# A change to a kernel

A Trainium2 kernel in raw Bass. Each change is traced through the code before it is run; then its result is given, and at the end why.

## The inputs

From the reference program:

~~~python
D_MODEL = 1024
BATCH = 1
SEQ = 512
DEPTH = 1
DEC_BATCH = 8
DEC_SEQ = 16
PAST_LEN = 512
CHUNK = 64
N_MEM = 256
EPS = 1e-6
GDN_HEADS = 4
GDN_DK = 128
GDN_DV = 128
GDN_CONV = 4
GDN_QK = GDN_HEADS * GDN_DK
GDN_V = GDN_HEADS * GDN_DV
GDN_CONV_DIM = 2 * GDN_QK + GDN_V
SC_DIM = 256
SC_GROUPS = 4
SC_CONV = 3
SB_HEADS = 4
SB_DH = 64
SB_W = SB_HEADS * SB_DH
SB_BLOCK = 128
D_MIX = GDN_V + SC_DIM + SB_W
IN_SIZES = (GDN_QK, GDN_QK, GDN_V, GDN_V, GDN_HEADS, GDN_HEADS,
            SC_DIM, SC_DIM, SC_DIM, SB_W, SB_W, SB_W)
D_IN = 2 * GDN_QK + 2 * GDN_V + 2 * GDN_HEADS + 3 * SC_DIM + 3 * SB_W
MEM_HEADS = 4
MEM_DH = 128
MEM_W = MEM_HEADS * MEM_DH
D_FF = 2816
FFN_CONV = 3
kernel_name = "hybrid_streaming_encoder_step"
F32 = jnp.float32
~~~

The reference program's inputs, by name, type and shape:

~~~text
x_prompt: float32 [1, 512, 1024]
x_sample: float32 [8, 16, 1024]
mem_prompt: float32 [1, 256, 1024]
state_gdn: float32 [1, 8, 4, 128, 128]
cache_gdn_conv: float32 [1, 8, 3, 1536]
cache_sc_conv: float32 [1, 8, 2, 256]
cache_sb_k: float32 [1, 8, 512, 4, 64]
cache_sb_v: float32 [1, 8, 512, 4, 64]
cache_mem_k: float32 [1, 8, 256, 4, 128]
cache_mem_v: float32 [1, 8, 256, 4, 128]
cache_ffn_conv: float32 [1, 8, 2, 2816]
norm_mix_g: float32 [1, 1024]
w_in: float32 [1, 1024, 3592]
gdn_conv_w: float32 [1, 4, 1536]
gdn_A_log: float32 [1, 4]
gdn_dt_bias: float32 [1, 4]
gdn_norm_g: float32 [1, 128]
sc_conv_w: float32 [1, 3, 256]
sc_norm_g: float32 [1, 256]
sb_norm_g: float32 [1, 256]
w_mix_out: float32 [1, 1024, 1024]
norm_mem_g: float32 [1, 1024]
mem_in_norm_g: float32 [1, 1024]
w_mq: float32 [1, 1024, 512]
w_mk: float32 [1, 1024, 512]
w_mv: float32 [1, 1024, 512]
mq_norm_g: float32 [1, 128]
mk_norm_g: float32 [1, 128]
w_mo: float32 [1, 512, 1024]
norm_ffn_g: float32 [1, 1024]
w_gate: float32 [1, 1024, 2816]
w_up: float32 [1, 1024, 2816]
ffn_conv_w: float32 [1, 3, 2816]
w_down: float32 [1, 2816, 1024]
~~~

## The kernel

This version passes the check below. Parts that the changes do not touch are left out, as marked.

~~~python
import concourse.bass as bass
from concourse import mybir
from contextlib import ExitStack
import math
F32 = mybir.dt.float32
F32R = mybir.dt.float32r
ALU = mybir.AluOpType
ACT = mybir.ActivationFunctionType
AX = mybir.AxisListType
P = 128
D_MODEL, SEQ, DEC_BATCH, DEC_SEQ, PAST_LEN = 1024, 512, 8, 16, 512
KD = D_MODEL // P
TOK = SEQ + DEC_BATCH * DEC_SEQ
PT = SEQ // P
NT = TOK // P
HALF = TOK // 2
# ... lines 17 to 22 left out
FT = D_FF // P
# ... lines 24 to 26 left out
PAD = 3
RMAX = 14.0
RING = 6
BLK = 2048
LEVELS = 7
# ... lines 32 to 44 left out
ARENA = 16512
R0 = ARENA
R1 = R0 + NT * D_MODEL * 4
R2 = R1 + 2 * KD * TOK * 4
RF = R2 + 5 * BLK * 4
R3 = R2 + 6 * BLK * 4
CQ = R3 + 16 * TOK * 4
KT = CQ + 2 * TOK * 4
YB = KT + 2 * TOK * 4
TILE = 2048
# ... lines 55 to 61 stand in the diff
    ctx = ExitStack()
    with ctx:
        at_r5 = [R5]
        def at(name, shape, offset, dt=F32):
            return nc.alloc_sbuf_tensor_at(name, shape, dt, offset=offset)
        def keep(name, shape, dt=F32):
# ... lines 68 to 70 left out
            t = at(name, shape, at_r5[0], dt)
# ... lines 72 to 77 left out
        xres = at("xres", [P, NT, D_MODEL], R0)
# ... lines 79 to 85 left out
        hhi = at("hhi", [P, KD, TOK], R1, F32R)
        hlo = at("hlo", [P, KD, TOK], R1 + KD * TOK * 4, F32R)
# ... lines 88 to 120 left out
        wraw = [at(f"wraw{n}", [P, BLK], R2 + BLK * 4 * n) for n in range(3)]
# ... lines 122 to 139 left out
        gmem = at("gmem", [P, D_MODEL], R3 + 30720)
        xn2 = [at(f"xn2{n}", [P, D_MODEL], R3 + 34816 + 4096 * n) for n in range(2)]
        junk2 = at("junk2", [P, D_MODEL], R3 + 43008)
        gffn = at("gffn", [P, D_MODEL], R3 + 47104)
        probs = [at(f"probs{n}", [P, HEADS, N_MEM], R3 + 30720 + 4096 * n) for n in range(2)]
        probT = [at(f"probT{n}", [P, HEADS, 2, P], R3 + 38912 + 4096 * n) for n in range(2)]
        qz = [at(f"qz{n}", [P, HEADS, P], (EARLY + 12288, R5 + 11520)[n]) for n in range(2)]
        oms = at("oms", [P, HEADS, P], R3 + 30720)
        mkout = at("mkout", [P, 2, 512], R3 + 51200)
        pz = [at(f"pz{n}", [P, HEADS, 2, P], RF + 2 * TILE * n) for n in range(2)]
# ... lines 150 to 163 stand in the diff
        scC = at("scC", [P, 2, TOK], at_r5[0] - 2 * TOK * 4)
        w8pad = at("w8pad", [P, KD, 32], MEMV)
        memkT = keep("memkT", [P, HEADS, N_MEM])
        assert at_r5[0] == MEMV
        memv = keep("memv", [P, 2, 512])
        at_cb = at_r5[0]
        cb = [keep(f"cb{n}", [P, 672]) for n in range(2)]
        LTb = [at(f"LTb{n}", [P, HEADS, BLOCK], at_cb + BT * n) for n in range(NT)]
        smp_v, smp_kb, smp_kd = [at(f"smp_{n}", [P, HEADS, P], o) for n, o in
                                 (("v", at_cb), ("kb", at_cb + 2688), ("kd", RF + 3 * TILE))]
        xn3 = [at(f"xn3{n}", [P, D_MODEL], at_r5[0] - 2 * 2688 - 4096 * (2 - n)) for n in range(2)]
        junk3 = at("junk3", [P, D_MODEL], at_r5[0] - 2 * 2688)
        ident = keep("ident", [P, P])
        ones = keep("ones", [P, P])
        uptri = keep("uptri", [P, P])
        up16 = keep("up16", [P, P])
        same16 = keep("same16", [P, P])
# ... lines 181 to 187 stand in the diff
        newm = keep("newm", [P, 224])
        newi = keep("newi", [P, 224])
        own8 = keep("own8", [P, DEC_BATCH])
# ... lines 191 to 221 left out
        fcw = flanes[:, 0:FT * 3].rearrange("p (a b) -> p a b", b=3)
        cacheF = flanes[:, FT * 3:FT * 19].rearrange("p (a b) -> p a b", b=16)
        fcst = at("fcst", [P, FT, 18], R5 + 1696)
        assert at_r5[0] <= 229344, at_r5[0]
        bank = [ctx.enter_context(nc.psum_tensor(f"bank{b}", [P, 512], F32)) for b in range(8)]
        bank_full = [sem(f"bank_full{b}") for b in range(8)]
        bank_free = [sem(f"bank_free{b}") for b in range(8)]
        w_loaded = [sem(f"w_loaded{n}") for n in range(3)]
        s = {n: sem(n) for n in (
# ... lines 231 to 233 left out
            "l2_ready", "ratio_act", "ratio_ready", "decay_row", "decay_src", "beta_src", "gates", "gates_act", "dif_ready", "dt_ready", "dtu_ready", "small_exp",
            "lt_ready", "xt0_ready", "xb_ready", "xt_zero", "lb_ready", "lm_ready", "kd_ready", *[f"v_cache_loaded{n}" for n in range(DEC_BATCH)],
            *[f"k_cache_loaded{n}" for n in range(DEC_BATCH)], "yb_ready", "apart_zero", "apart_ready", "A_ready", "q_blocks", "past_ready", "st_loaded", "vm_ready", "sqf_ready", "rf_ready", "y_ready",
# ... lines 237 to 243 stand in the diff
            return bank[b][:, :].rearrange("p (a b) -> p a b", a=4)
        def conv_s(t):
            return t[:, PAD + SEQ:PAD + SEQ + DEC_BATCH * (PAD + DEC_SEQ)].rearrange("p (b t) -> p b t", b=DEC_BATCH)
        def apart(t, n):
            return t.rearrange("p a (b c t) -> p a b c t", b=DEC_BATCH // 2, c=2)[:, :, :, n, :]
        def act_slots(n):
            j = n % (FIRST + KD)
            return (first_hi[:, j, :], first_lo[:, j, :]) if j < FIRST else (hhi[:, j - FIRST, :], hlo[:, j - FIRST, :])
# ... lines 252 to 264 left out
        use = {}
# ... lines 266 to 270 left out
        def filled(eng, key):
            b, n = use[key]
            eng.wait_ge(bank_full[b], n)
            return b
        def evacuated(eng, key):
            b, n = use[key]
            eng.wait_ge(bank_free[b], n)
# ... lines 278 to 286 left out
        def passed(eng, key):
            kind, what = ends[key]
            if kind == "bank":
                filled(eng, what)
            else:
                eng.wait_ge(s["kstep"], what)
        def quarter(t, c, k):
# ... lines 294 to 301 stand in the diff
            return len(blocks) - 1
        def rows(w, k0, nk, c0):
            blocks.append((w[k0 * P:(k0 + nk) * P, c0:c0 + 512].rearrange("(k p) c -> p k c", p=P), nk, 512))
# ... lines 305 to 313 left out
        B_MQ = [cols(A["w_mq"], 256 * n) for n in range(2)]
        B_MV = [rows(A["w_mv"], k, 4, 0) for k in (0, 4)]
        B_MO = [[rows(A["w_mo"], 0, 4, 512 * h)] for h in range(2)]
# ... lines 317 to 323 stand in the diff
                return whi_gate[:, :].rearrange("p (k c) -> p k c", k=nk)
            return t[i % len(t)][:, 0:nk * n].rearrange("p (k c) -> p k c", k=nk)
        NI = 20
        SB_ITEMS = [("p", h, i) for i in range(PT) for h in (0, 1)] + [("s", p, None) for p in range(4)] \
# ... lines 328 to 331 left out
        UNITS = [(name, i, c, h) for name, i in [("sC", B_SC), ("sx", B_SX)] + [(("qkv", n), b) for n, b in enumerate(B_QKV)]
# ... lines 333 to 344 left out
        def _(pe):
# ... lines 346 to 355 left out
            def done(ins, key):
                ins.then_inc(bank_full[use[key][0]], 1)
# ... lines 358 to 361 left out
            def across(name, i, hi, lo, cs=(0, 1), ready=lambda c, k: None):
                lo_cut(pe, i)
                wh, wl = wv(whi, i), wv(wlo, i)
                for c in cs:
                    keys = [(name, c, h) for h in range(2)]
                    bs = [take(k) for k in keys]
                    for k in range(KD):
                        ready(c, k)
                        for w, parts in ((wh, (hi, lo)), (wl, (hi,))):
                            for h in range(2):
                                for a in parts:
                                    ins = T.matmul(bank[bs[h]][:, 0:HALF], w[:, k, c * P:(c + 1) * P],
                                                   a[:, k, h * HALF:(h + 1) * HALF],
                                                   start=(k == 0 and w is wh and a is hi),
                                                   stop=(k == KD - 1 and w is wl))
                                if k == KD - 1 and w is wl:
                                    done(ins, keys[h])
                ends[i] = ("bank", keys[1])
# ... lines 380 to 410 left out
            def down(name, half, blks, left, tiles, ready=None, behind=lambda i: None, cut=lo_cut):
# ... lines 412 to 415 left out
                for i in blks:
                    cut(pe, i)
                    wh, wl = wv(whi, i), wv(wlo, i)
                    for kk in range(blocks[i][1]):
                        if ready:
                            ready(half, k)
                        hi, lo = left(half, k)
# ... lines 423 to 436 left out
            def rows_tiles(name, half, blks, left, ts):
# ... lines 438 to 440 left out
                for i in blks:
# ... lines 442 to 444 left out
                    for b, t in zip(bs, ts):
                        tt = slice(t * P, (t + 1) * P)
                        for kk in range(blocks[i][1]):
                            hi, lo = left(half, k + kk)
# ... lines 449 to 467 left out
            def scores(n):
                kind, x, i = SB_ITEMS[n]
# ... lines 470 to 480 left out
                for b2 in range(2):
                    bt = 2 * x + b2
                    pe.wait_ge(s[f"k_cache_loaded{bt}"], 16)
                    for hp in range(2):
                        g = 2 * b2 + hp
                        r = slice(32 * g, 32 * g + 32)
                        last = T.matmul(bank[zo][r, :], qbl[:, hp, bt, :], kTs[bt][:, hp, :], start=True, stop=True)
                        if g == 3:
                            done(last, ("z", n, 0))
                        last = T.matmul(bank[zn][r, 0:P], qbl[:, hp, bt, :], kT[:, hp, SEQ:TOK], start=True, stop=True)
                        if g == 3:
                            done(last, ("z", n, 1))
            def turn_probs(n):
                kind, x, i = SB_ITEMS[n]
                pe.wait_ge(s["A_ready"], n + 1)
                nb = i + 1 if kind == "p" else 5
                lo = 640 - nb * P
# ... lines 498 to 521 left out
            def values(n):
                kind, x, i = SB_ITEMS[n]
# ... lines 524 to 578 left out
            across(("cq", 0), B_CQ, hhi, hlo, ready=lambda c, k: pe.wait_ge(s["hlo_ready"], k + 1) if c == 0 else None)
# ... lines 580 to 977 left out
                    rows_tiles("mo", half, B_MO[half], lambda h, k: (omhi[:, k, :], omlo[:, k, :]), (n,))
# ... lines 979 to 1007 left out
            across_half(("gate", 0), B_GU[0][0], 0)
            turn_norm3(4)
            across_half(("up", 0), B_GU[0][1], 0)
            for n in range(3, NT):
                for g in range(2):
# ... lines 1013 to 1020 stand in the diff
                    o = bank[take(key)][:, 0:HALF]
                    for k in range(half_block):
                        T.matmul(o, w[0][:, k, :], a[0][:, k, :], start=(k == 0), stop=False)
                        T.matmul(o, w[0][:, k, :], a[1][:, k, :], start=False, stop=False)
                        ins = T.matmul(o, w[1][:, k, :], a[0][:, k, :], start=False, stop=(k == half_block - 1))
                    done(ins, key)
# ... lines 1027 to 1039 stand in the diff
                product((name, "p5"), t_part(0), s_part(0))
# ... lines 1041 to 1054 stand in the diff
                return act_slots(FT * h + k)
            down("dn", 0, B_DN[0], left_a, NT, ready_a)
            down("dn", 1, B_DN[1], left_a, NT, ready_a)
        @block.sync
        def _(sp):
            D = sp.dma_start
            def load_w(i):
                if i >= 3:
                    passed(sp, i - 3)
                D(wv(wraw, i), blocks[i][0]).then_inc(w_loaded[i % 3], 16)
            D(gains[:, :, :], A["gains"]).then_inc(s["gains_loaded"], 16)
            D(wv(wraw, 0)[:, 0:2, :], blocks[0][0][:, 0:2, :]).then_inc(s["w_first"], 16)
            for p in range(X_PARTS):
                if p == 1:
                    D(wv(wraw, 0)[:, 2:4, :], blocks[0][0][:, 2:4, :]).then_inc(w_loaded[0], 16)
                D(xT[:, 2 * p:2 * p + 2, :], A["xT"][:, 2 * p:2 * p + 2, :]).then_inc(s[f"x_loaded{p}"], 16)
            load_w(1)
            D(lanes[:, :], A["lanes"]).then_inc(s["small_loaded"], 16)
            load_w(2)
            D(mrow[0][:, :], A["mem_prompt"][0:P, :]).then_inc(s["mrow_loaded"], 16)
            D(mrow[1][:, :], A["mem_prompt"][P:2 * P, :]).then_inc(s["mrow_loaded"], 16)
            def load_mem_k(bt):
                D(kmT[bt][:, :, :], A["cache_mem_k"][bt]).then_inc(s[f"k_cache_loaded{bt}"], 16)
            def load_k(bt):
                D(kTs[bt][:, :, :], A["cache_sb_k"][bt]).then_inc(s[f"k_cache_loaded{bt}"], 16)
            def load_v(bt):
                D(vraw[bt][:, :, :], A["cache_sb_v"][bt].rearrange("(j p) c -> p j c", p=P)).then_inc(s[f"v_cache_loaded{bt}"], 16)
            for i in range(3, B_OUT[0][0]):
# ... lines 1083 to 1103 left out
                if i == B_QKV[1]:
                    for t in range(NT):
                        evacuated(sp, ("ck", 0, t))
                    for col, name in ((0, "sb_k"), (256, "sb_v")):
                        D(O["p_" + name].rearrange("(t p) c -> p t c", p=P), ckv[:, 0:PT, col:col + 256])\
                            .then_inc(s["out_sb"], 16)
                        D(O["s_" + name], ckv[:, PT, col:col + 256]).then_inc(s["out_sb"], 16)
            sp.wait_ge(s["conv_done"], 14)
            D(O["gdn_conv"], cst[:, :, :]).then_inc(s["out_rows"], 16)
            D(O["sc_conv"], scst[:, :, :]).then_inc(s["out_rows"], 16)
# ... lines 1114 to 1116 left out
            for bt in range(DEC_BATCH):
                D(stS[:, bt, :, :], A["state_gdn"][bt].rearrange("h k v -> k h v")).then_inc(s["st_loaded"], 16)
# ... lines 1119 to 1121 left out
            D(xres[:, 0:PT, :], A["x_prompt"].rearrange("(t p) c -> p t c", p=P)).then_inc(s["xres_loaded"], 16)
            D(xres[:, PT, :], A["x_sample"]).then_inc(s["xres_loaded"], 16)
            D(O["p_gdn_state"].rearrange("h k v -> k h v"), stP[(PT - 1) % 2][:, :, :]).then_inc(s["out_pstate"], 16)
# ... lines 1125 to 1127 left out
            for bt in range(DEC_BATCH):
                D(O["s_gdn_state"][bt].rearrange("h k v -> k h v"), stS[:, bt, :, :]).then_inc(s["out_sstate"], 16)
            D(memT[:, :, :], A["memT"]).then_inc(s["memT_loaded"], 16)
            load_mem_k(2)
            load_w(B_OUT[1][1])
            sp.wait_ge(s["ylo_ready"], 8)
            D(gmem[:, :], A["norm_mem_g"].partition_broadcast(P)).then_inc(s["gm_loaded"], 16)
            D(flanes[:, :], A["flanes"]).then_inc(s["f_loaded"], 16)
            for bt in (3, 4):
                load_mem_k(bt)
            for i in range(B_MK[0], B_MO[0][0] + 1):
                load_w(i)
                if i == B_MQ[1]:
                    D(gffn[:, :], A["norm_ffn_g"].partition_broadcast(P)).then_inc(s["gm_loaded"], 16)
                    for t in range(2):
                        evacuated(sp, ("mk", 0, t))
                    D(O["p_mem_k"].rearrange("(t p) c -> p t c", p=P), mkout[:, :, :]).then_inc(s["out_mk"], 16)
# ... lines 1145 to 1153 left out
            passed(sp, B_MV[1])
# ... lines 1155 to 1158 left out
            for t in range(2):
                evacuated(sp, ("mv", 0, t))
            D(O["p_mem_v"].rearrange("(t p) c -> p t c", p=P), memv[:, :, :]).then_inc(s["out_mv"], 16)
            load_w(B_GU[0][0])
# ... lines 1163 to 1168 stand in the diff
            for i in range(B_DN[0][0] + 2, NB):
                load_w(i)
            for half in range(2):
                for t in range(NT):
                    evacuated(sp, ("dn", half, t))
                    c = slice(512 * half, 512 * half + 512)
                    dst = O["y_prompt"][t * P:(t + 1) * P, c] if t < PT else O["y_sample"][:, c]
                    D(dst, xres[:, t, c]).then_inc(s["out_y"], 16)
            for name, n in (("out_sb", 4), ("out_mk", 1), ("out_mv", 1), ("out_rows", 2), ("out_frows", 1),
                            ("out_pstate", 1), ("out_sstate", DEC_BATCH), ("out_y", 2 * NT)):
                sp.wait_ge(s[name], 16 * n)
        @block.gpsimd
        def _(pool):
            G = nc.gpsimd
            chain = [0]
            def link(ins):
                chain[0] += 1
                ins.then_inc(s["pool_chain"], 1)
                pool.wait_ge(s["pool_chain"], chain[0])
            sel = G.affine_select
            upper, lower = half64(0), half64(1)
            G.memset(epsc[:, :], EPS).then_inc(s["eps_ready"], 1)
            G.memset(ones[:, :], 1.0).then_inc(s["ones_ready"], 1)
# ... lines 1192 to 1194 left out
            def cut_lo(i):
                pool.wait_ge(s["w_hi_ready"], i + 1)
                G.tensor_tensor(wv(wlo, i), wv(wraw, i), wv(whi, i).bitcast(F32), ALU.subtract)\
                    .then_inc(s["w_lo_ready"], 1)
# ... lines 1199 to 1202 left out
            G.tensor_tensor(add4[:, :], add4[:, :], ident[:, 96:104], ALU.add).then_inc(s["add4_ready"], 1)
            pool.wait_ge(s["small_loaded"], 16)
            G.tensor_copy(w8pad[:, :, 0:8], w8raw[:, :, :]).then_inc(s["w8_ready"], 1)
# ... lines 1206 to 1236 left out
            for l in range(LEVELS):
                up = lmask[:, l + 1, :] if l < LEVELS - 1 else uptri[:, :]
# ... lines 1239 to 1247 left out
            G.tensor_scalar(newi[:, :], newm[:, :], -1.0, 1.0, ALU.mult, ALU.add).then_inc(s["consts"], 1)
# ... lines 1249 to 1296 left out
            G.memset(apart_q[:, :, :, :], 0.0).then_inc(s["apart_zero"], 1)
# ... lines 1298 to 1305 left out
            for n, f in enumerate(GN):
# ... lines 1307 to 1309 left out
                G.tensor_tensor(mxlo[:, f, :], mixed(f), mxhi[:, f, :].bitcast(F32), ALU.subtract)\
                    .then_inc(s["ylo_ready"], 1)
            passed(pool, B_MV[1])
            for n in range(2):
                ins = G.memset(pz[n][:, :, :, :], 0.0)
            ins.then_inc(s["pz_ready"], 1)
            for n in range(3):
                for g in range(2):
                    evacuated(pool, ("norm3", n, g))
# ... lines 1319 to 1324 stand in the diff
            e = act_e
            chain = [0]
            def link(ins):
                chain[0] += 1
                ins.then_inc(s["act_chain"], 1)
                e.wait_ge(s["act_chain"], chain[0])
            def cut_hi(i):
                e.wait_ge(w_loaded[i % 3], 16 * (i // 3 + 1))
                if i == B_GU[0][0]:
# ... lines 1334 to 1344 stand in the diff
            def hi_part(kind, n, dst):
                for g in range(2):
                    b = filled(e, (kind, n, g))
                    V(dst[:, 4 * g:4 * g + 4], quad(b), ACT.Copy).then_inc(s["h_hi_ready"], 1)
# ... lines 1349 to 1352 left out
            def token_hi(p):
                e.wait_ge(s[f"x_loaded{p}"], 16)
                for k in (2 * p, 2 * p + 1):
                    V(xhi[:, k, :], xT[:, k, :], ACT.Copy, scale=gains[:, 0, k:k + 1]).then_inc(s["xhi_ready"], 1)
# ... lines 1357 to 1361 left out
            e.wait_ge(w_loaded[0], 16)
            V(whi[0][:, BLK // 2:BLK], wraw[0][:, BLK // 2:BLK], ACT.Copy).then_inc(s["w_hi_ready"], 1)
# ... lines 1364 to 1378 left out
            for k in range(KD):
                e.wait_ge(s["hf_ready"], k + 1)
                V(hhi[:, k, :], xT[:, k, :], ACT.Copy).then_inc(s["hhi_ready"], 1)
            b = filled(e, ("rcol", 0))
            V(rcol[:, :], bank[b][:, 0:8 * NT].rearrange("p (t e) -> p t e", e=8)[:, :, 0], ACT.Copy).then_inc(bank_free[b], 1)
            evacuated(e, ("rcol", 0))
            for t in range(NT):
                b = filled(e, ("ck", 0, t))
                V(ckv[:, t, :], bank[b][:, :], ACT.Copy, scale=rcol[:, t:t + 1]).then_inc(bank_free[b], 1)
# ... lines 1388 to 1393 left out
            def gate(ct):
                e.wait_ge(s["conv_done"], ct + 3)
                V(cb[ct % 2][:, PAD:PAD + TOK], qkvz[:, ct, :], ACT.Sigmoid).then_inc(s["sig_ready"], 1)
            def conv_half(ct, key, h):
                t = cb[ct % 2]
                b = filled(e, key)
                if h == 0:
                    V(t[:, PAD:PAD + HALF], bank[b][:, 0:HALF], ACT.Copy).then_inc(bank_free[b], 1)
                    return
                V(t[:, PAD + HALF:PAD + SEQ], bank[b][:, 0:SEQ - HALF], ACT.Copy)
                V(conv_s(t)[:, :, PAD:], bank[b][:, SEQ - HALF:HALF].rearrange("p (b t) -> p b t", b=DEC_BATCH),
                  ACT.Copy).then_inc(bank_free[b], 1)
            def to_conv(ct, keys):
                conv_half(ct, keys[0], 0)
                conv_half(ct, keys[1], 1)
# ... lines 1409 to 1414 left out
            def sb_in(n):
                kind, x, i = SB_ITEMS[n]
# ... lines 1417 to 1428 left out
            def sb_turned(n):
                nb = SB_ITEMS[n][2] + 1 if SB_ITEMS[n][0] == "p" else 5
                for g in range(at_banks(n)):
                    b = filled(e, ("AT", n, g))
                    w = min(4, nb - 4 * g) * P
                    V(att_t[n % DEEP][:, 512 * g:512 * g + w], bank[b][:, 0:w], ACT.Copy).then_inc(bank_free[b], 1)
            def to_sbuf_half(dst, key, h):
                b = filled(e, key)
                V(dst[:, h * HALF:(h + 1) * HALF], bank[b][:, 0:HALF], ACT.Copy).then_inc(bank_free[b], 1)
# ... lines 1438 to 1446 left out
            def keys_out():
                for hp in range(2):
                    for g, (c0, w) in enumerate(((0, SEQ), (SEQ, P))):
                        b = filled(e, ("kT", hp, g))
                        V(kT[:, hp, c0:c0 + w], bank[b][:, 0:w], ACT.Copy).then_inc(bank_free[b], 1)
            def to_yc(hp):
                b = filled(e, ("oc", hp))
                V(yc[:, hp, 0:SEQ], bank[b][:, :], ACT.Copy).then_inc(bank_free[b], 1)
# ... lines 1455 to 1462 left out
            def values_out(n):
# ... lines 1464 to 1467 left out
                V(ovs[x % 2][:, :], bank[b][:, 0:P], ACT.Copy).then_inc(bank_free[b], 1)
# ... lines 1469 to 1563 left out
            for l in range(1, LEVELS - 1):
                for i in TILES_AT[l]:
                    b = filled(e, ("Y", l, i))
                    V(Xb[i][:, :, :], packed(b), ACT.Copy).then_inc(bank_free[b], 1)
# ... lines 1568 to 1570 left out
            for i in range(PT):
                b = filled(e, ("X", LEVELS - 2, i))
                V(Xb[i][upper, :, :], packed(b)[upper, :, :], ACT.Copy).then_inc(bank_free[b], 1)
            for i in range(PT):
                b = filled(e, ("Y", LEVELS - 1, i))
                V(Xb[i][lower, :, :], packed(b)[lower, :, :], ACT.Copy, scale=-1.0).then_inc(bank_free[b], 1)
# ... lines 1577 to 1588 left out
            def vn_part(i):
                b = filled(e, ("vn", i))
                V((smp_vn if i == PT else scr[8 + i % 2])[:, :, :], quad(b), ACT.Copy).then_inc(bank_free[b], 1)
            def o_part(i):
                b = filled(e, ("o", i) if i < PT else ("oT", 0))
                V(qkvz[:, 0:HEADS, i * P:(i + 1) * P], quad(b), ACT.Copy).then_inc(bank_free[b], 1)
# ... lines 1595 to 1603 left out
            def y_hi(n):
                e.wait_ge(s["y_ready"], n + 1)
                V(mxhi[:, GN[n], :], mixed(GN[n]), ACT.Copy).then_inc(s["yhi_ready"], 1)
# ... lines 1607 to 1609 left out
            for i in range(PT):
# ... lines 1611 to 1617 left out
                elif i == 1:
                    b = filled(e, ("o", PT))
                    V(smp_o[:, :, :], quad(b), ACT.Copy).then_inc(bank_free[b], 1)
# ... lines 1621 to 1669 left out
            for t in range(2):
                b = filled(e, ("memkT", t))
                V(memkT[:, :, t * P:(t + 1) * P], quad(b), ACT.Copy).then_inc(bank_free[b], 1)
# ... lines 1673 to 1698 left out
            def om_part(i):
                b = filled(e, ("om", i))
                V(omhi[:, :, i * P:(i + 1) * P], quad(b), ACT.Copy).then_inc(s["om_hi"], 1)
# ... lines 1702 to 1727 left out
            V(oms[:, :, :], quad(b), ACT.Copy).then_inc(bank_free[b], 1)
# ... lines 1729 to 1731 left out
            square_rows(3, 12, "mo", junk3)
            norm_hi("norm3", 2)
            square_rows(4, 12, "mo", junk3)
            cut_hi(27)
            norm_hi("norm3", 3)
            def act_hi(n):
                half, k = divmod(n, FT)
                if n >= FIRST + KD:
                    passed(e, ("dn",) + divmod(n - FIRST - KD, FT))
                elif n >= FIRST:
                    filled(e, (("up", FT // 2 - 1), 1, 1))
# ... lines 1743 to 1754 stand in the diff
                        for c0 in range(2):
                            conv_half(c0, (("gate", 0), c0, 0), 0)
                        norm_hi("norm3", 4)
                        for c0 in range(2):
# ... lines 1759 to 1767 stand in the diff
                    e.wait_ge(s["ffn_conv"], ct + 1)
                    V(act[:, ct, :], act[:, ct, :], ACT.Silu).then_inc(s["ffn_silu"], 1)
                if j == 0:
                    filled(e, (("gate", 0), 1, 1))
# ... lines 1772 to 1778 stand in the diff
                if n % 4 == 3 and n >= KD and nxt < NB:
                    cut_hi(nxt)
                    nxt += 1
            while nxt < NB:
                cut_hi(nxt)
                nxt += 1
        @block.vector
        def _(dve):
            V = nc.vector
            chain = [0]
            def link(ins):
                chain[0] += 1
# ... lines 1791 to 1796 stand in the diff
            for t in cb:
                V.memset(t[:, 0:PAD], 0.0)
            def lo_part(kind, n, hi, lo):
                for g in range(2):
                    lo_part.count += 1
                    dve.wait_ge(s["h_hi_ready"], lo_part.count)
                    b, _ = use[(kind, n, g)]
                    V.tensor_tensor(lo[:, 4 * g:4 * g + 4], quad(b), hi[:, 4 * g:4 * g + 4].bitcast(F32), ALU.subtract)\
# ... lines 1805 to 1809 left out
            def hidden_lo(k):
                dve.wait_ge(s["hhi_ready"], k + 1)
                V.tensor_tensor(hlo[:, k, :], xT[:, k, :], hhi[:, k, :].bitcast(F32), ALU.subtract).then_inc(s["hlo_ready"], 1)
            def token_lo(k):
                dve.wait_ge(s["xhi_ready"], k + 1)
                V.scalar_tensor_tensor(out=xlo[:, k, :], in0=xT[:, k, :], scalar=gains[:, 0, k:k + 1],
                                       in1=xhi[:, k, :].bitcast(F32), op0=ALU.mult, op1=ALU.subtract).then_inc(s["xlo_ready"], 1)
# ... lines 1817 to 1869 left out
            def conv(t, out, w, taps, state, npads):
                first = PAD + 1 - taps
                ts, os = conv_s(t), out[:, SEQ:TOK].rearrange("p (b t) -> p b t", b=DEC_BATCH)
                keep_n = taps - 1
                V.tensor_copy(state[:, 0:keep_n], t[:, PAD + SEQ - keep_n:PAD + SEQ])
                V.tensor_copy(state[:, keep_n:].rearrange("p (b t) -> p b t", b=DEC_BATCH),
                              ts[:, :, PAD + DEC_SEQ - keep_n:])
                for k in range(taps):
                    a, bb = t[:, first + k:first + k + SEQ], ts[:, :, first + k:first + k + DEC_SEQ]
                    if k == 0:
                        V.tensor_scalar(out[:, 0:SEQ], a, w[:, 0:1], None, ALU.mult)
                        ins = V.tensor_scalar(os, bb, w[:, 0:1], None, ALU.mult)
                    else:
                        V.scalar_tensor_tensor(out=out[:, 0:SEQ], in0=a, scalar=w[:, k:k + 1], in1=out[:, 0:SEQ],
                                               op0=ALU.mult, op1=ALU.add)
                        ins = V.scalar_tensor_tensor(out=os, in0=bb, scalar=w[:, k:k + 1], in1=os,
                                                     op0=ALU.mult, op1=ALU.add)
                    if k < taps - 1:
                        link(ins)
                return ins
            def pads(t, cache, n):
                link(V.tensor_copy(conv_s(t)[:, :, PAD - n:PAD], cache.rearrange("p (b t) -> p b t", b=DEC_BATCH)))
            def gdn_conv(ct):
# ... lines 1893 to 1898 left out
                conv(t, qkvz[:, ct, :], gcw[:, ct, :], 4, cst[:, ct, :], 3).then_inc(s["conv_done"], 1)
# ... lines 1900 to 1903 left out
            def short_conv(c):
# ... lines 1905 to 1919 left out
                conv(t, yb[:, c, :], scw[:, c, :], 3, scst[:, c, :], 2).then_inc(s["conv_done"], 1)
# ... lines 1921 to 1924 left out
            def weights(n):
                kind, x, i = SB_ITEMS[n]
# ... lines 1927 to 1958 left out
            def query_norm(i):
                dve.wait_ge(s["decay_row"], i + 1)
                V.tensor_tensor(rsrc[i % 2][0][:, :, :], rsrc[i % 2][0][:, :, :], qdiag[i % 2][:, :, :], ALU.add)                    .then_inc(s["decay_src"], 1)
# ... lines 1962 to 2049 left out
            for l in range(1, LEVELS - 1):
                if l == 1:
                    gate_yb(1, 0)
                for i in TILES_AT[l]:
                    b = filled(dve, ("dX", l, i))
                    if l < last_level(i):
                        V.tensor_tensor(XTb[i][:, :, :], XTb[i][:, :, :], packed(b), ALU.subtract).then_inc(bank_free[b], 1)
# ... lines 2057 to 2128 left out
            def add_res(name, half, t):
                b = filled(dve, (name, half, t))
                c = slice(512 * half, 512 * half + 512)
                V.tensor_tensor(xres[:, t, c], xres[:, t, c], bank[b][:, :], ALU.add).then_inc(bank_free[b], 1)
            def scaled_rows(kind, n, base, g, xn):
                evacuated(dve, ({"norm2": "out", "norm3": "mo"}[kind], 1, n))
                dve.wait_ge(s["rstd_ready"], {"norm2": 1, "norm3": 1 + NT}[kind] + n)
# ... lines 2136 to 2194 left out
            def om_part(i):
                dve.wait_ge(s["om_hi"], i + 1)
                b, _ = use[("om", i)]
                c = slice(i * P, (i + 1) * P)
                V.tensor_tensor(omlo[:, :, c], quad(b), omhi[:, :, c].bitcast(F32), ALU.subtract).then_inc(bank_free[b], 1)
# ... lines 2200 to 2202 left out
            for n in range(2):
                V.tensor_copy(apart(qz[n][:, :, :], n), apart(qm[:, :, SEQ:TOK], n)).then_inc(s["qz_ready"], 1)
# ... lines 2205 to 2255 left out
            def act_lo(n):
                half, k = divmod(n, FT)
                dve.wait_ge(s["ahi_ready"], n + 1)
                hi, lo = act_slots(n)
                V.tensor_tensor(lo, act[:, k, :], hi.bitcast(F32), ALU.subtract).then_inc(s["alo_ready"], 1)
            def token_sums():
# ... lines 2262 to 2269 left out
                dve.wait_ge(s["quarters"], 2)
                raw = [t[:, :, :] for t in sraw]
                link(V.tensor_tensor(raw[0], x(1, 0), x(1, 1), ALU.add))
                V.tensor_tensor(raw[2], x(0, 0), x(1, 0), ALU.subtract)
                link(V.tensor_tensor(raw[1], raw[0], x(0, 0), ALU.subtract))
                V.tensor_tensor(raw[3], x(0, 1), raw[1], ALU.subtract).then_inc(s["s_raw"], 4)
            def token_sums_lo():
                for n in range(4):
# ... lines 2278 to 2336 stand in the diff
                        ct = 2 * j + c
                        dve.wait_ge(s["ffn_silu"], ct + 1)
# ... lines 2339 to 2354 stand in the diff
                if n % 4 == 3 and n >= KD:
                    cut_lo(nxt)
                    nxt += 1
            for i in range(nxt, NB):
                cut_lo(i)
# ... lines 2360 to 2406 left out
    for name, shape, _ in _OUTS:
# ... lines 2408 to 2416 left out
~~~

## The check

Each version is built for the chip and then run in the instruction-level simulator with its race detector on. The run must end, and the outputs must be finite and agree with the reference within bounds. A version can fail by a data race, a semaphore race, a deadlock, NaN or inf, wrong values, a read of memory that it has not written, or a refusal by the build. The simulator fills memory that was never written with NaN and refuses most reads of bytes that still belong to an earlier tile. The race detector takes semaphore waits and drains, with what follows from them, as order. Queue order serves between TensorE's matmuls and transposes, except in the row-tile case below; on another engine it does not order a compute instruction's write after an earlier compute instruction's read, whatever the distance. It also counts as data races, when nothing orders them, two engines on one PSUM bank and 32-partition quadrant, reads included; two matmuls from different row tiles of one tiling mode into one bank and quadrant; and two Pool instructions in which different Q7 cores both read or both write the same 16 partitions, the cores being counted from each operand's start partition. A wait on an engine's compute instruction covers its earlier compute instructions. Most reads of SBUF or PSUM bytes last written under another tensor's name are refused, padding included.

## Change 1, to the kernel above

~~~diff
--- before.py
+++ after.py
@@ -55,7 +55,7 @@
 DEEP = 4
 FIRST = 3
 WARM = 18
-SEVEN = range(1, 9)
+SEVEN = {"gate": range(2, 10), "up": range(1, 10)}
 R5 = R3 + FT * TOK * 4
 MEMV = R5 + NT * 2048 + 2 * TOK * 4 + HEADS * N_MEM * 4
 def hybrid_step(nc, A, O):
@@ -150,14 +150,11 @@
         act = at("act", [P, FT, TOK], R3)
         half_block = KD // 2
         S_HI = [EARLY + 5120 * n for n in range(3)] + [R3 + 51200]
-        S_LO = [R5 + 3328 + 5120 * n for n in range(3)] + [R3 + 46080]
+        S_LO = [R5 + 3328 + 5120 * n for n in range(3)]
         shi = [at(f"shi{n}", [P, half_block, HALF], o, F32R) for n, o in enumerate(S_HI)]
-        slo = [at(f"slo{n}", [P, half_block, HALF], o, F32R) for n, o in enumerate(S_LO)]
-        sraw = [at(f"sraw{n}", [P, half_block, HALF], o) for n, o in enumerate(S_LO)]
         u1, u2, u3 = [at(f"u{n + 1}", [P, HALF], R5 + 3328 + 15360 + HALF * 4 * n) for n in range(3)]
         u4 = at("u4", [P, HALF], RF + 3 * TILE)
-        traw = at("traw", [P, 3, half_block, P], RF)
-        tlo = at("tlo", [P, 3, half_block, P], RF, F32R)
+        v1, v2, v3 = [at(f"v{n + 1}", [P, HALF], R0 + 12288 + HALF * 4 * n) for n in range(3)]
         first_hi, first_lo = [at(f"first_{n}", [P, FIRST, TOK], EARLY + FIRST * TOK * 4 * i, F32R) for i, n in enumerate(("hi", "lo"))]
         ckv = keep("ckv", [P, NT, 512])
         yc = keep("yc", [P, 2, TOK])
@@ -181,7 +178,13 @@
         same64 = keep("same64", [P, P])
         lmask = keep("lmask", [P, LEVELS, P])
         at_ones = at_r5[0] - (5 + LEVELS) * P * 4
-        thi = at("thi", [P, 3, half_block, P], at_ones, F32R)
+        T_AT = {"gate": (R0, R0 + 6144), "up": (RF, at_ones)}
+        traw = {n: at(f"traw_{n}", [P, 3, half_block, P], o[0]) for n, o in T_AT.items()}
+        tlo = {n: at(f"tlo_{n}", [P, 3, half_block, P], o[0], F32R) for n, o in T_AT.items()}
+        thi = {n: at(f"thi_{n}", [P, 3, half_block, P], o[1], F32R) for n, o in T_AT.items()}
+        S_LO.append(at_r5[0])
+        slo = [at(f"slo{n}", [P, half_block, HALF], o, F32R) for n, o in enumerate(S_LO)]
+        sraw = [at(f"sraw{n}", [P, half_block, HALF], o) for n, o in enumerate(S_LO)]
         xq = {(0, 0): at("xq11", [P, half_block, HALF], RF), (0, 1): at("xq12", [P, half_block, HALF], at_ones),
               (1, 0): at("xq21", [P, half_block, HALF], R3 + 51200), (1, 1): at("xq22", [P, half_block, HALF], R3 + 46080)}
         bident = keep("bident", [P, BLOCK])
@@ -237,7 +240,8 @@
             "yhi_ready", "ylo_ready", "xres_loaded", "gm_loaded", "f_loaded", "qroot_ready", "qscale_ready",
             "max_ready", "prob_ready", "om_hi", "qz_ready", "ffn_conv", "ffn_silu", "ahi_ready",
             "alo_ready", "out_sb", "out_mk", "out_mv", "out_rows", "out_frows", "out_pstate", "out_sstate",
-            "quarters", "s_raw", "s_hi", "s_lo", "t_raw", "t_hi", "t_lo", "out_y", "dve_chain", "act_chain", "pool_chain")}
+            "quarters", "s_raw", "s_hi", "s_lo", *[f"t{n}_{k}" for n in ("raw", "hi", "lo") for k in ("gate", "up")],
+            "rows_kept", "rows_back", "out_y", "dve_chain", "act_chain", "pool_chain")}
         def flat(t):
             return t[:, :, :].rearrange("p a b -> p (a b)")
         def quad(b):
@@ -294,8 +298,10 @@
             return t[:, half_block * k:half_block * (k + 1), HALF * c:HALF * (c + 1)]
         def corner(t, k, c):
             return t[:, half_block * k:half_block * (k + 1), P * c:P * (c + 1)]
-        def up_block(j):
-            return B_GU[j][1]
+        def gu_block(kind, j):
+            return B_GU[j][1 if kind == "up" else 0]
+        def seventh(kind, j):
+            return j - SEVEN[kind][0] + 1
         blocks = []
         def cols(w, c0, n=256):
             blocks.append((w[:, c0:c0 + n].rearrange("(k p) c -> p k c", p=P), KD, n))
@@ -317,7 +323,8 @@
         B_GU = [(cols(A["w_gate"], 256 * n), cols(A["w_up"], 256 * n)) for n in range(FT // 2)]
         B_DN = [[rows(A["w_down"], k, min(4, FT - k), 512 * h) for k in range(0, FT, 4)] for h in range(2)]
         NB = len(blocks)
-        SEVEN_BLOCKS = [up_block(j) for j in SEVEN]
+        SEVEN_BLOCKS = {gu_block(kind, j): (kind, j) for kind in SEVEN for j in SEVEN[kind]}
+        kept = nc.dram_tensor("kept_rows", (P, NT, D_MODEL), F32).ap()
         def wv(t, i):
             _, nk, n = blocks[i]
             if t is whi and i == B_GU[0][0]:
@@ -1013,8 +1020,8 @@
                     evacuated(pe, ("norm3", n, g))
             across_half(("gate", 0), B_GU[0][0], 1)
             across_half(("up", 0), B_GU[0][1], 1)
-            def seven(j):
-                i, name = up_block(j), ("up", j)
+            def seven(kind, j):
+                i, name = gu_block(kind, j), (kind, j)
                 lo_cut(pe, i)
                 wh, wl = wv(whi, i), wv(wlo, i)
                 def product(key, w, a):
@@ -1027,13 +1034,13 @@
                 def w_part(k, c):
                     return corner(wh, k, c), corner(wl, k, c)
                 def t_part(n):
-                    return thi[:, n], tlo[:, n]
+                    return thi[kind][:, n], tlo[kind][:, n]
                 def x_part(c, k):
                     return quarter(hhi, c, k), quarter(hlo, c, k)
                 def s_part(n):
                     return shi[n], slo[n]
                 product((name, "p1"), w_part(0, 0), x_part(0, 0))
-                pe.wait_ge(s["t_lo"], j - SEVEN[0] + 1)
+                pe.wait_ge(s["tlo_" + kind], seventh(kind, j))
                 pe.wait_ge(s["s_lo"], 4)
                 product((name, "p6"), t_part(1), s_part(1))
                 product((name, "p7"), w_part(0, 1), s_part(2))
@@ -1041,14 +1048,14 @@
                 product((name, 0, 0), w_part(1, 0), x_part(0, 1))
                 product((name, 0, 1), t_part(2), x_part(1, 1))
                 product((name, 1, 0), w_part(1, 1), s_part(3))
-                use[name, 1, 1] = use[name, 1, 0]
+                use[name, 1, 1] = use[name, 1, 0] if kind == "up" else use[name, "p5"]
                 ends[i] = ("bank", (name, 1, 0))
             for j in range(1, FT // 2):
-                across(("gate", j), B_GU[j][0], hhi, hlo)
-                if j in SEVEN:
-                    seven(j)
-                else:
-                    across(("up", j), B_GU[j][1], hhi, hlo)
+                for kind in ("gate", "up"):
+                    if j in SEVEN[kind]:
+                        seven(kind, j)
+                    else:
+                        across((kind, j), gu_block(kind, j), hhi, hlo)
             def ready_a(h, k):
                 pe.wait_ge(s["alo_ready"], FT * h + k + 1)
             def left_a(h, k):
@@ -1163,6 +1170,17 @@
             filled(sp, ("ms", PT, 1))
             load_mem_v(7)
             for i in range(B_GU[0][1], B_DN[0][0] + 2):
+                if i == B_GU[1][1]:
+                    for t in range(NT):
+                        for half in range(2):
+                            evacuated(sp, ("mo", half, t))
+                    D(kept, xres[:, :, :]).then_inc(s["rows_kept"], 16)
+                if i == B_DN[0][0]:
+                    last = SEVEN["gate"][-1]
+                    passed(sp, gu_block("gate", last))
+                    sp.wait_ge(s["ffn_conv"], 2 * last + 2)
+                    sp.wait_ge(s["rows_kept"], 16)
+                    D(xres[:, :, :], kept).then_inc(s["rows_back"], 16)
                 load_w(i)
             sp.wait_ge(s["ffn_conv"], FT)
             D(O["ffn_conv"], fcst[:, :, :]).then_inc(s["out_frows"], 16)
@@ -1319,6 +1337,22 @@
             for k in range(2):
                 G.tensor_tensor(xq[0, k][:, :, :], quarter(hhi, 0, k).bitcast(F32), quarter(hlo, 0, k).bitcast(F32), ALU.add)\
                     .then_inc(s["quarters"], 1)
+            def weight_sums(kind, j):
+                i, t = gu_block(kind, j), traw[kind]
+                pool.wait_ge(w_loaded[i % 3], 16 * (i // 3 + 1))
+                passed(pool, gu_block(kind, j - 1))
+                w = wv(wraw, i)
+                G.tensor_tensor(t[:, 0], corner(w, 0, 1), corner(w, 0, 0), ALU.subtract)
+                G.tensor_tensor(corner(w, 0, 1), corner(w, 1, 1), corner(w, 0, 1), ALU.subtract).then_inc(s["traw_" + kind], 1)
+                pool.wait_ge(s["traw_" + kind], 2 * seventh(kind, j) - 1)
+                link(G.tensor_tensor(t[:, 1], corner(w, 1, 1), t[:, 0], ALU.subtract))
+                G.tensor_tensor(t[:, 2], corner(w, 1, 0), t[:, 1], ALU.subtract).then_inc(s["traw_" + kind], 1)
+            pool.wait_ge(s["s_raw"], 4)
+            weight_sums("up", 1)
+            pool.wait_ge(s["rows_kept"], 16)
+            for j in SEVEN["gate"]:
+                weight_sums("gate", j)
+                weight_sums("up", j)
         @block.scalar
         def _(act_e):
             V = nc.scalar.activation
@@ -1334,11 +1368,13 @@
                     filled(e, ("ms", PT, 1))
                 elif i >= 2:
                     passed(e, i - 2)
-                if i in SEVEN_BLOCKS:
-                    e.wait_ge(s["t_raw"], SEVEN_BLOCKS.index(i) + 1)
+                kind, j = SEVEN_BLOCKS.get(i, (None, 0))
+                if kind:
+                    e.wait_ge(s["traw_" + kind], 2 * seventh(kind, j) - 1)
                 V(wv(whi, i), wv(wraw, i), ACT.Copy).then_inc(s["w_hi_ready"], 1)
-                if i in SEVEN_BLOCKS:
-                    V(thi[:, :, :, :], traw[:, :, :, :], ACT.Copy).then_inc(s["t_hi"], 1)
+                if kind:
+                    e.wait_ge(s["traw_" + kind], 2 * seventh(kind, j))
+                    V(thi[kind][:, :, :, :], traw[kind][:, :, :, :], ACT.Copy).then_inc(s["thi_" + kind], 1)
             def rstd(col, n=1, width=D_MODEL, sem="rstd_ready"):
                 link(V(stat[:, 1, col:col + n], stat[:, 0, col:col + n], ACT.Ln, bias=epsc[:, :], scale=1.0 / width))
                 V(stat[:, 2, col:col + n], stat[:, 1, col:col + n], ACT.Exp, scale=-0.5).then_inc(s[sem], 1)
@@ -1743,12 +1779,21 @@
                 evacuated(e, (("up", k // 2), k % 2, 0))
                 evacuated(e, (("up", k // 2), k % 2, 1))
                 V(act_slots(n)[0], act[:, k, :], ACT.Copy).then_inc(s["ahi_ready"], 1)
+            def first_copy(kind, j, t):
+                b = filled(e, ((kind, j), "p1"))
+                V(t[:, :], bank[b][:, 0:HALF], ACT.Copy).then_inc(bank_free[b], 1)
             for j in range(FT // 2):
                 if j == FT // 2 - 1:
                     for n in range(FIRST):
                         act_hi(n)
+                if j in SEVEN["gate"]:
+                    first_copy("gate", j, v1)
+                if j > 0:
+                    cut_hi(gu_block("up", j))
                 for c in range(2):
                     ct = 2 * j + c
+                    if j in SEVEN["gate"]:
+                        continue
                     if ct >= 2:
                         e.wait_ge(s["ffn_conv"], ct - 1)
                     if ct == 0:
@@ -1759,9 +1804,8 @@
                             conv_half(c0, (("gate", 0), c0, 1), 1)
                     elif ct >= 2:
                         to_conv(ct, [(("gate", j), c, h) for h in range(2)])
-                if j in SEVEN:
-                    b = filled(e, (("up", j), "p1"))
-                    V(u1[:, :], bank[b][:, 0:HALF], ACT.Copy).then_inc(bank_free[b], 1)
+                if j in SEVEN["up"]:
+                    first_copy("up", j, u1)
                 cut_hi(28 + 2 * j)
                 for c in range(2):
                     ct = 2 * j + c
@@ -1772,7 +1816,7 @@
                     for n in range(4):
                         e.wait_ge(s["s_raw"], n + 1)
                         V(shi[n][:, :, :], sraw[n][:, :, :], ACT.Copy).then_inc(s["s_hi"], 1)
-                cut_hi(29 + 2 * j)
+            cut_hi(B_DN[0][1])
             nxt = B_DN[0][0] + 2
             for n in range(FIRST, 2 * FT):
                 act_hi(n)
@@ -1791,6 +1835,9 @@
                 ins.then_inc(s["dve_chain"], 1)
                 dve.wait_ge(s["dve_chain"], chain[0])
             def cut_lo(i):
+                kind, j = SEVEN_BLOCKS.get(i, (None, 0))
+                if kind:
+                    dve.wait_ge(s["traw_" + kind], 2 * seventh(kind, j))
                 dve.wait_ge(s["w_hi_ready"], i + 1)
                 V.tensor_tensor(wv(wlo, i), wv(wraw, i), wv(whi, i).bitcast(F32), ALU.subtract)\
                     .then_inc(s["w_lo_dve"], 1)
@@ -2278,59 +2325,87 @@
                     dve.wait_ge(s["s_hi"], n + 1)
                     V.tensor_tensor(slo[n][:, :, :], sraw[n][:, :, :], shi[n][:, :, :].bitcast(F32), ALU.subtract)\
                         .then_inc(s["s_lo"], 1)
-            def weight_sums(j):
-                i = up_block(j)
-                dve.wait_ge(w_loaded[i % 3], 16 * (i // 3 + 1))
-                passed(dve, up_block(j - 1))
-                w = wv(wraw, i)
-                V.tensor_tensor(traw[:, 0], corner(w, 0, 1), corner(w, 0, 0), ALU.subtract)
-                link(V.tensor_tensor(corner(w, 0, 1), corner(w, 1, 1), corner(w, 0, 1), ALU.subtract))
-                link(V.tensor_tensor(traw[:, 1], corner(w, 1, 1), traw[:, 0], ALU.subtract))
-                V.tensor_tensor(traw[:, 2], corner(w, 1, 0), traw[:, 1], ALU.subtract).then_inc(s["t_raw"], 1)
-            def weight_sums_lo(j):
-                dve.wait_ge(s["t_hi"], j - SEVEN[0] + 1)
-                V.tensor_tensor(tlo[:, :, :, :], traw[:, :, :, :], thi[:, :, :, :].bitcast(F32), ALU.subtract)\
-                    .then_inc(s["t_lo"], 1)
+            def weight_sums_lo(kind, j):
+                dve.wait_ge(s["thi_" + kind], seventh(kind, j))
+                V.tensor_tensor(tlo[kind][:, :, :, :], traw[kind][:, :, :, :], thi[kind][:, :, :, :].bitcast(F32), ALU.subtract)\
+                    .then_inc(s["tlo_" + kind], 1)
             def times(ct, h, other):
                 hs = slice(h * HALF, (h + 1) * HALF)
                 return V.tensor_tensor(act[:, ct, hs], act[:, ct, hs], other, ALU.mult)
-            def up_first(j):
-                name = ("up", j)
+            def plus(out, a, b):
+                return V.tensor_tensor(out, a, bank[b][:, 0:HALF], ALU.add)
+            def add_p6(name, t1, t2):
                 evacuated(dve, (name, "p1"))
                 b = filled(dve, (name, "p6"))
-                V.tensor_tensor(u2[:, :], u1[:, :], bank[b][:, 0:HALF], ALU.add).then_inc(bank_free[b], 1)
+                plus(t2[:, :], t1[:, :], b).then_inc(bank_free[b], 1)
+            def add_p7(name, t2, t3):
+                evacuated(dve, (name, "p6"))
+                b = filled(dve, (name, "p7"))
+                plus(t3[:, :], t2[:, :], b).then_inc(bank_free[b], 1)
+                evacuated(dve, (name, "p7"))
             def up_rest(j):
                 name = ("up", j)
-                evacuated(dve, (name, "p6"))
-                b = filled(dve, (name, "p7"))
-                V.tensor_tensor(u3[:, :], u2[:, :], bank[b][:, 0:HALF], ALU.add).then_inc(bank_free[b], 1)
-                evacuated(dve, (name, "p7"))
                 b = filled(dve, (name, "p5"))
-                V.tensor_tensor(u4[:, :], u3[:, :], bank[b][:, 0:HALF], ALU.add)
-                V.tensor_tensor(u2[:, :], u2[:, :], bank[b][:, 0:HALF], ALU.add).then_inc(bank_free[b], 1)
+                plus(u4[:, :], u3[:, :], b)
+                plus(u2[:, :], u2[:, :], b).then_inc(bank_free[b], 1)
                 evacuated(dve, (name, "p5"))
                 dve.wait_ge(s["ffn_silu"], 2 * j + 2)
                 times(2 * j + 1, 1, u4[:, :])
                 for c, h, t in ((0, 0, u1), (0, 1, u3), (1, 0, u2)):
                     b = filled(dve, (name, c, h))
-                    link(V.tensor_tensor(t[:, :], t[:, :], bank[b][:, 0:HALF], ALU.add))
+                    link(plus(t[:, :], t[:, :], b))
                     times(2 * j + c, h, t[:, :]).then_inc(bank_free[b], 1)
+            def to_conv(c, h, t, b):
+                if h == 0:
+                    return plus(cb[c][:, PAD:PAD + HALF], t[:, :], b)
+                n = SEQ - HALF
+                V.tensor_tensor(cb[c][:, PAD + HALF:PAD + SEQ], t[:, 0:n], bank[b][:, 0:n], ALU.add)
+                return V.tensor_tensor(conv_s(cb[c])[:, :, PAD:], t[:, n:HALF].rearrange("p (b t) -> p b t", b=DEC_BATCH),
+                                       bank[b][:, n:HALF].rearrange("p (b t) -> p b t", b=DEC_BATCH), ALU.add)
+            def gate_conv(ct):
+                for h in range(2):
+                    evacuated(dve, (("gate", ct // 2), ct % 2, h))
+                conv(cb[ct % 2], act[:, ct, :], fcw[:, ct, :], 3, fcst[:, ct, :], 2).then_inc(s["ffn_conv"], 1)
+            def gate_rest(j):
+                name = ("gate", j)
+                b = filled(dve, (name, "p5"))
+                to_conv(1, 1, v3, b)
+                plus(v2[:, :], v2[:, :], b).then_inc(bank_free[b], 1)
+                evacuated(dve, (name, "p5"))
+                for c in range(2):
+                    pads(cb[c], cacheF[:, 2 * j + c, :], 2)
+                for c, h, t in ((0, 0, v1), (0, 1, v3), (1, 0, v2)):
+                    b = filled(dve, (name, c, h))
+                    to_conv(c, h, t, b).then_inc(bank_free[b], 1)
+                    if (c, h) != (0, 0):
+                        gate_conv(2 * j + c)
             token_sums()
             for j in range(FT // 2):
                 if j == FT // 2 - 1:
                     for n in range(FIRST):
                         act_lo(n)
-                for c in range(2):
-                    ct = 2 * j + c
-                    t = cb[ct % 2]
-                    pads(t, cacheF[:, ct, :], 2)
-                    for h in range(2):
-                        evacuated(dve, (("gate", j), c, h))
-                    conv(t, act[:, ct, :], fcw[:, ct, :], 3, fcst[:, ct, :], 2).then_inc(s["ffn_conv"], 1)
-                if j in SEVEN:
-                    up_first(j)
+                if j in SEVEN["gate"]:
+                    add_p6(("gate", j), v1, v2)
+                if j > 0:
+                    cut_lo(gu_block("up", j))
+                if j in SEVEN["gate"]:
+                    add_p7(("gate", j), v2, v3)
+                if j in SEVEN["up"]:
+                    weight_sums_lo("up", j)
+                if j in SEVEN["gate"]:
+                    gate_rest(j)
+                else:
+                    for c in range(2):
+                        pads(cb[c], cacheF[:, 2 * j + c, :], 2)
+                        gate_conv(2 * j + c)
+                if j in SEVEN["up"]:
+                    add_p6(("up", j), u1, u2)
                 cut_lo(28 + 2 * j)
-                if j in SEVEN:
+                if j in SEVEN["up"]:
+                    add_p7(("up", j), u2, u3)
+                if j + 1 in SEVEN["gate"]:
+                    weight_sums_lo("gate", j + 1)
+                if j in SEVEN["up"]:
                     up_rest(j)
                 else:
                     for c in range(2):
@@ -2339,16 +2414,13 @@
                         for h in range(2):
                             b = filled(dve, (("up", j), c, h))
                             times(ct, h, bank[b][:, 0:HALF]).then_inc(bank_free[b], 1)
-                if j + 1 in SEVEN:
-                    weight_sums(j + 1)
                 if j == 0:
                     token_sums_lo()
-                cut_lo(29 + 2 * j)
-                if j + 1 in SEVEN:
-                    weight_sums_lo(j + 1)
+            cut_lo(B_DN[0][1])
             nxt = B_DN[0][0] + 2
             for n in range(FIRST, 2 * FT):
                 if n == FT + 6:
+                    dve.wait_ge(s["rows_back"], 16)
                     for t in range(NT):
                         add_res("dn", 0, t)
                 act_lo(n)
~~~

### Trace

1. The diff, hunk by hunk.
- `SEVEN` becomes gate j=2..9 and up j=1..9 (it was up 1..8).
- `S_LO[3]` moves; `traw`, `tlo` and `thi` become one set per kind. The gate set goes to R0, R0+6144 and `v1..v3` at R0+12288. `slo[3]`/`sraw[3]` go to the end of `lmask`.
- Semaphores: `traw_/thi_/tlo_` per kind, plus `rows_kept` and `rows_back`.
- Block helpers, a block dictionary, and DRAM `kept_rows`.
- PE: `seven(kind, j)`, with `use[gate,1,1]` set to p5's bank.
- SP: xres saved before block 29 and restored before block 48.
- Pool: takes over `weight_sums`, incrementing twice per block.
- ACT: `cut_hi` with two waits, `first_copy`, `cut_hi(up j)` at the top of the loop, no `to_conv` for seven-gates.
- DVE: `cut_lo` waits on traw, new gate path, changed order, a `rows_back` wait.

2. Addresses. NT=5, TOK=640. R0=16512, R1=36992, R2=77952, RF=118912, R3=127104, R5=183424, MEMV=202880. `cb` starts at 206976 and `ident` at 212352. `at_ones`=212864 and `lmask` ends at 219008. The gate set takes 6144+6144+3840=16128 of xres's 20480 bytes. `slo[3]` is 219008..224128, over `bident`, `newm`, `newi`, `own8` and names in lines 191-221, which are left out. It lies below 229344. Whether a name there is still live cannot be read.

3. Is xres saved before it is overwritten? SP waits for all "mo" evacuations, then `D(kept, xres...)` raises `rows_kept`. Pool waits for 16 before gate 2. ACT's `thi["gate"]` follows `traw_gate`. `v1` follows gate 2's p1, which needs `cut_lo(30)`, which waits `traw_gate>=2`. All three sit behind the save. The norm3 reads of xres precede PE's gate 1, which Pool awaits with `passed`.

4. Restore. SP waits `passed` for gate 9, `ffn_conv>=20` and `rows_kept`. The v reads end in `gate_rest(9)`, before conv 19 raises the count to 20. PE's reads of thi/tlo gate end with block 44. `add_res("dn",0,t)` waits `rows_back`, and load 48 is not needed for `ffn_conv` 20, so no cycle forms there.

5. Semaphore counts. `seventh("up",1)`=1: ACT waits 1, then 2, and DVE waits 2. Gate 2: 1 and 2. Gate 9: `seventh`=8, waits 15 and 16. Up 9: 17 and 18. Only Pool increments these, and it does so in block order. `cut_hi` order is 28 (j=0), 29, 30 (j=1) ... 46 (j=9), 47, 48 (j=10), 49; DVE's order is the same, so `w_hi_ready>=i+1` stays right.

6. Deadlock at j=1? Pool needs `s_raw` 4, load 29 and `passed` up 0. ACT `cut_hi(29)` needs those sums. DVE `cut_lo(29)` follows. PE's gate 1 needs only block 28, cut at j=0. At j=5, `weight_sums_lo("gate",6)` needs ACT's `cut_hi(38)`, which needs up 5's p1 and gate 5. Up 5's `tlo_up` was given before `gate_rest(5)`. Each wait is met by earlier work.

7. DVE hazards on `cb` and the temporaries. `to_conv(1,1,...)` at j writes `cb[1]`, which conv 2j-1 read. DVE has since waited on bank_free counts that its own later adds raised (`evacuated(dve, (name, "p6"))`), so those reads are covered. `v2 +=` comes after the p7 wait. At j=10 ACT writes `cb` behind `ffn_conv` 19 and 20. `u1` for j+1 is written after p1 of up j+1, whose `cut_lo` follows `up_rest(j)`. These hold.

8. Pool's `weight_sums`: `t[:, 0]` reads `corner(w, 0, 1)` and the next instruction writes that corner, with no wait between. By the check's rule, queue order on Pool does not order a write after an earlier read. The old DVE pair had the same shape in a version that passes, so this place is doubtful and stays a secondary suspicion. Operands are SBUF only, so Pool may touch them.

9. With up now reaching j=9, what overwrites the token-sum operands afterwards? `slo[3]` was moved away from act rows 18-19 for that reason. `shi[3]` at R3+51200 is act 20-21, written by DVE conv 20 after `up_rest(9)` has waited for (up 9, 1, 0), so that one closes. `shi[0..2]` lie at EARLY, EARLY+5120 and EARLY+10240, up to EARLY+15360. `first_hi` is at EARLY for 3*640*4=7680 bytes and `first_lo` at EARLY+7680. So `first_hi` covers all of `shi[0]` and half of `shi[1]`.

10. Who writes `first_hi`, and after what? ACT, at the top of j=10: `for n in range(FIRST): act_hi(n)`. For n=0,1,2 the first two branches of `act_hi` do not apply (n>=FIRST is false). There remain `evacuated(e, (("up", k // 2), k % 2, 0))` and its twin, which name up 0 and up 1 only. Then `V(act_slots(n)[0], act[:, k, :], ACT.Copy)` writes `first_hi[:, n, :]`.

11. ACT's earlier waits in j=9: `first_copy("gate", 9, v1)`; `cut_hi(45)`, with `passed(43)`; `first_copy("up", 9, u1)`, which is filled by up 9's p1; `cut_hi(46)`, with `passed(44)` = gate 9 and w_loaded of 46, whose load waits `passed(43)` = up 8; silu 18 and 19 behind `ffn_conv` 19 and 20, both raised in `gate_rest(9)`. None covers up 9 beyond p1.

12. What PE reads after p1 of up 9: `product((name, "p6"), t_part(1), s_part(1))`, p7 with `shi[2]`, p5 with `s_part(0)`. So `shi[1]` and `shi[0]` are read after the last point ACT has waited for, while ACT may write those bytes. DVE's `up_rest(9)` waits for the final product, but ACT awaits nothing from it before `act_hi(0)`. Before the change the last seven was up 8, and ACT's `to_conv` on gate 9's banks stood behind it. That came from PE's in-order completion, as the Trainium skill's TensorE page has it (matmuls start and complete in program order). With up 9 added, that cover is gone.

13. DVE's `first_lo` over the rest of `shi[1]` and `shi[2]` comes after `up_rest(9)`, hence safe. Only ACT's write is exposed.

14. Weighing. The overlap of `first_hi` with `shi[0]`/`shi[1]` at up 9 is unordered on every schedule, so the race detector should report it whatever the timing; the values might or might not suffer. The Pool pair in step 8 would have the same class. The hidden names under `slo[3]` remain unknown. No deadlock or illegal operand appeared. The forecast is a data race between ACT's `act_hi` copies and TensorE's p6/p5 reads.

Verdict before the run: it fails with a data race (chance of passing: 7 in 100).

### Result

The version failed with a data race.

~~~text
RaceCondition: Single-core race (core 0)
WRITE(first_hi_233) without proper synchronization with prior op READ(shi0_222) which is PE instruction #4898, but this WRITE is only synchronized with PE instructions through #4871.
Prior Instruction I-6095 :  PE Matmult out=[dt.float32@bank7_set:[[512, 128], [1, 320]]] in=[dt.float32r@shi0_222_set:[[1280, 128], [1, 320]], dt.float32r@tlo_up_264_set:[[1536, 128], [1, 128]]] start_tensor_calc=False stop_tensor_calc=False tile_size=(128, 128) tile_position=(0, 0) 
Current Instruction I-9003 : ACT Activation wait:S[bank_free6]>=34 out=[dt.float32r@first_hi_233_set:[[1920, 128], [1, 640]]] in=[dt.float32@act_221_set:[[14080, 128], [1, 640]], 0, 1, 0] func=ActivationFunctionType.Copy  update:S[ahi_ready]++1
~~~

## Trying a fix

Steps 9 to 12 found it. The write of `first_hi` is ACT's `act_hi` at the top of j=10, whose only bank waits (here bank_free6>=34) name up 0 or 1. PE instruction #4898 is up 9's p5, `t_part(0)` with `shi[0]` into bank 7, beyond the covered #4871. ACT must await that p5; later products read only `shi[3]`.

~~~diff
--- before.py
+++ after.py
@@ -1785,4 +1785,5 @@
             for j in range(FT // 2):
                 if j == FT // 2 - 1:
+                    filled(e, (("up", j - 1), "p5"))
                     for n in range(FIRST):
                         act_hi(n)
~~~

Matmuls complete in order, so the count of p5 also covers p6's read of `shi[1]` and p7's of `shi[2]`. No cycle forms: p5 needs cuts 46, the T sums and bank releases, all issued by ACT before j=10 or by DVE without `act_hi(0)`. Only ACT waits more and no count changes. The remaining risk is a fault that this one hid, in the restore of `xres` or the last blocks; both were retraced and look ordered. Chance of passing: 83 in 100.

The patched version passed the check.

The run confirms that ACT's wait for up 9's p5, before `first_hi` is written, closes the race, and no hidden fault showed; the patched version was not run on a chip. It cures the fault: p5 is the last product that reads `shi[0]` or `shi[1]`. It gives up only the overlap of ACT's three early copies with p6, p7 and p5 of up 9. The change stays whole, and no further place to mend shows. One detail of the try is wrong: up 9's block is 45, so its p5 needs cut 45, while cut 46 is gate 10's. The raw T sums come from Pool, which waits for no `act_hi`. That no cycle forms still holds, because ACT and DVE both issue cut 45 before j=10.

## Why change 1 failed

The deciding rule comes from the Trainium skill's architecture page: engines run independently, and only a semaphore orders ACT's write after PE's read. ACT could overwrite the operand on a chip as well; wrong values there are not run.

The trace in hindsight. Steps 10 to 12 decided it.

The patched version settles open doubts for the simulator only. Step 8's Pool pair, `t[:, 0]` reading `corner(w, 0, 1)` before the next instruction writes it, stands there unchanged and was not refused; why it is accepted is not printed. The names under `slo[3]` in step 2, resting on left-out lines, gave no failure either. Step 12 also names p6's read of `shi[1]`, a pair that the tool did not report; it follows from the addresses, and the same wait covers it.

To carry over. When a change lets a loop's last user of a shared region run one trip later, or drops a wait on the way, list every later writer of those bytes, under whatever name, and check that each is ordered after the new last read, by its own wait, a drain or a chain of these (between TensorE's matmuls queue order serves, except in the row-tile case), and not just after the first product of that trip.
